# Repacking of the score matmul operands (K, Q and a new K correction tile) in the latent-attention phase

A Trainium2 kernel in Tile, reviewed for correctness before it was run.

## The reference

~~~python
import math
import jax
import jax.numpy as jnp
from jax import lax
import numpy as np
D_MODEL = 1024
BATCH = 1
SEQ = 512
DEPTH = 1
DEC_BATCH = 1
DEC_SEQ = 2048
PAST_LEN = 128
HEAD_DIM = 64
A_HEADS = D_MODEL // 128
A_KV_HEADS = 2
A_GROUP = A_HEADS // A_KV_HEADS
A_WIDTH = A_HEADS * HEAD_DIM
A_KV_WIDTH = A_KV_HEADS * HEAD_DIM
WINDOW = 128
BLOCK = 128
B_HEADS = D_MODEL // 128
Q_LORA = 3 * D_MODEL // 8
KV_LORA = D_MODEL // 4
NOPE_DIM = 64
ROPE_DIM = 32
V_DIM = 64
B_WIDTH = B_HEADS * V_DIM
ROPE_THETA = 10000.0
EPS = 1e-6
IN_WIDTHS = (A_WIDTH, A_KV_WIDTH, A_KV_WIDTH, A_WIDTH, Q_LORA, KV_LORA, ROPE_DIM, B_WIDTH, 2 * D_MODEL)
IN_SPLITS = tuple(sum(IN_WIDTHS[: i + 1]) for i in range(len(IN_WIDTHS) - 1))
D_IN = sum(IN_WIDTHS)
kernel_name = "hybrid_swa_mla_gated_encoder"
def rms_norm(x, gain):
    x32 = x.astype(jnp.float32)
    y = x32 * lax.rsqrt(jnp.mean(x32 * x32, axis=-1, keepdims=True) + EPS)
    return (y * gain.astype(jnp.float32)).astype(x.dtype)
def alibi_slopes(n):
    start = 2.0 ** (-8.0 / n)
    return start ** jnp.arange(1, n + 1, dtype=jnp.float32)
def rope_tables(S, dtype):
    inv = 1.0 / (ROPE_THETA ** (jnp.arange(0, ROPE_DIM, 2, dtype=jnp.float32) / ROPE_DIM))
    ang = jnp.arange(S, dtype=jnp.float32)[:, None] * inv[None, :]
    return jnp.cos(ang).astype(dtype), jnp.sin(ang).astype(dtype)
def apply_rope(x, cos, sin):
    x1, x2 = jnp.split(x, 2, axis=-1)
    return jnp.concatenate([x1 * cos - x2 * sin, x1 * sin + x2 * cos], axis=-1)
def windowed_gqa(q, k, v, sink):
    B, S, _ = q.shape
    nb = S // BLOCK
    q = q.reshape(B, nb, BLOCK, A_KV_HEADS, A_GROUP, HEAD_DIM) * (HEAD_DIM ** -0.5)
    pad = ((0, 0), (BLOCK, BLOCK), (0, 0), (0, 0))
    kp = jnp.pad(k.reshape(B, S, A_KV_HEADS, HEAD_DIM), pad).reshape(B, nb + 2, BLOCK, A_KV_HEADS, HEAD_DIM)
    vp = jnp.pad(v.reshape(B, S, A_KV_HEADS, HEAD_DIM), pad).reshape(B, nb + 2, BLOCK, A_KV_HEADS, HEAD_DIM)
    kb = jnp.concatenate([kp[:, :-2], kp[:, 1:-1], kp[:, 2:]], axis=2)
    vb = jnp.concatenate([vp[:, :-2], vp[:, 1:-1], vp[:, 2:]], axis=2)
    s = jnp.einsum("bnqhgd,bnkhd->bnhgqk", q, kb).astype(jnp.float32)
    qi = jnp.arange(BLOCK)
    kj = jnp.arange(3 * BLOCK)
    rel = kj[None, :] - BLOCK - qi[:, None]
    kpos = jnp.arange(nb)[:, None] * BLOCK - BLOCK + kj[None, :]
    valid = (jnp.abs(rel) <= WINDOW)[None] & ((kpos >= 0) & (kpos < S))[:, None, :]
    dist = jnp.abs(rel).astype(jnp.float32)
    bias = (-alibi_slopes(A_HEADS)[:, None, None] * dist[None]).reshape(A_KV_HEADS, A_GROUP, BLOCK, 3 * BLOCK)
    s = jnp.where(valid[None, :, None, None], s + bias[None, None], -1e30)
    sink_l = sink.astype(jnp.float32).reshape(A_KV_HEADS, A_GROUP)[None, None, :, :, None, None]
    m = jnp.maximum(jnp.max(s, axis=-1, keepdims=True), sink_l)
    p = jnp.exp(s - m)
    denom = jnp.sum(p, axis=-1, keepdims=True) + jnp.exp(sink_l - m)
    p = (p / denom).astype(vb.dtype)
    o = jnp.einsum("bnhgqk,bnkhd->bnqhgd", p, vb)
    return o.reshape(B, S, A_WIDTH)
def mla(cq, ckv, kr, g_q, w_uq, g_kv, w_ukv):
    B, S, _ = cq.shape
    nb = S // BLOCK
    q = (rms_norm(cq, g_q) @ w_uq).reshape(B, S, B_HEADS, NOPE_DIM + ROPE_DIM)
    q_nope, q_rope = q[..., :NOPE_DIM], q[..., NOPE_DIM:]
    kv = (rms_norm(ckv, g_kv) @ w_ukv).reshape(B, S, B_HEADS, NOPE_DIM + V_DIM)
    k_nope, v = kv[..., :NOPE_DIM], kv[..., NOPE_DIM:]
    cos, sin = rope_tables(S, cq.dtype)
    q_rope = apply_rope(q_rope, cos[:, None, :], sin[:, None, :])
    k_rope = apply_rope(kr, cos, sin)
    scale = (NOPE_DIM + ROPE_DIM) ** -0.5
    q = jnp.concatenate([q_nope, q_rope], axis=-1) * scale
    k = jnp.concatenate([k_nope, jnp.broadcast_to(k_rope[:, :, None, :], (B, S, B_HEADS, ROPE_DIM))], axis=-1)
    qb = q.reshape(B, nb, BLOCK, B_HEADS, NOPE_DIM + ROPE_DIM).transpose(1, 0, 2, 3, 4)
    def attend(q_blk):
        s = jnp.einsum("bqhd,bkhd->bhqk", q_blk, k).astype(jnp.float32)
        p = jax.nn.softmax(s, axis=-1).astype(v.dtype)
        return jnp.einsum("bhqk,bkhd->bqhd", p, v)
    o = lax.map(attend, qb)
    return o.transpose(1, 0, 2, 3, 4).reshape(B, S, B_WIDTH)
def encoder_layer(x, c, w_ada, b_ada, g_norm, w_in, g_q, w_uq, g_kv, w_ukv, sink, w_oa, w_ob, w_out):
    mod = jax.nn.silu(c) @ w_ada + b_ada
    shift, scale, gate_res = jnp.split(mod, 3, axis=-1)
    h = rms_norm(x, g_norm) * (1.0 + scale[:, None, :]) + shift[:, None, :]
    proj = h @ w_in
    qa, ka, va, za, cq, ckv, kr, zb, gm = jnp.split(proj, IN_SPLITS, axis=-1)
    ya = windowed_gqa(qa, ka, va, sink) * jax.nn.silu(za)
    yb = mla(cq, ckv, kr, g_q, w_uq, g_kv, w_ukv) * jax.nn.silu(zb)
    ga, gb = jnp.split(jax.nn.sigmoid(gm), 2, axis=-1)
    merged = ga * (ya @ w_oa) + gb * (yb @ w_ob)
    return x + gate_res[:, None, :] * (merged @ w_out)
def setup_inputs(seed: int = 0) -> dict:
    key = jax.random.key(seed)
    ks = jax.random.split(key, 20)
    f32 = jnp.float32
    nrm = lambda k, shape, s: jax.random.normal(k, shape, f32) * s
    return {
        "x_prompt": nrm(ks[0], (BATCH, SEQ, D_MODEL), 1.0),
        "x_sample": nrm(ks[1], (DEC_BATCH, DEC_SEQ, D_MODEL), 1.0),
        "c_prompt": nrm(ks[2], (BATCH, D_MODEL), 1.0),
        "c_sample": nrm(ks[3], (DEC_BATCH, D_MODEL), 1.0),
        "w_ada": nrm(ks[4], (DEPTH, D_MODEL, 3 * D_MODEL), 0.5 * D_MODEL ** -0.5),
        "b_ada": nrm(ks[5], (DEPTH, 3 * D_MODEL), 0.01),
        "g_norm": 1.0 + nrm(ks[6], (DEPTH, D_MODEL), 0.01),
        "w_in": nrm(ks[7], (DEPTH, D_MODEL, D_IN), D_MODEL ** -0.5),
        "g_q": 1.0 + nrm(ks[8], (DEPTH, Q_LORA), 0.01),
        "w_uq": nrm(ks[9], (DEPTH, Q_LORA, B_HEADS * (NOPE_DIM + ROPE_DIM)), Q_LORA ** -0.5),
        "g_kv": 1.0 + nrm(ks[10], (DEPTH, KV_LORA), 0.01),
        "w_ukv": nrm(ks[11], (DEPTH, KV_LORA, B_HEADS * (NOPE_DIM + V_DIM)), KV_LORA ** -0.5),
        "sink": nrm(ks[12], (DEPTH, A_HEADS), 0.5),
        "w_oa": nrm(ks[13], (DEPTH, A_WIDTH, D_MODEL), A_WIDTH ** -0.5),
        "w_ob": nrm(ks[14], (DEPTH, B_WIDTH, D_MODEL), B_WIDTH ** -0.5),
        "w_out": nrm(ks[15], (DEPTH, D_MODEL, D_MODEL), D_MODEL ** -0.5),
        "g_final": 1.0 + nrm(ks[16], (D_MODEL,), 0.01),
    }
def reference(x_prompt, x_sample, c_prompt, c_sample, w_ada, b_ada, g_norm, w_in, g_q, w_uq, g_kv, w_ukv,
              sink, w_oa, w_ob, w_out, g_final):
    def trunk(x, c):
        for l in range(DEPTH):
            x = encoder_layer(x, c, w_ada[l], b_ada[l], g_norm[l], w_in[l], g_q[l], w_uq[l], g_kv[l], w_ukv[l],
                              sink[l], w_oa[l], w_ob[l], w_out[l])
        return rms_norm(x, g_final)
    y_prompt = trunk(x_prompt, c_prompt)
    y_sample = trunk(x_sample, c_sample)
    return (y_prompt, y_sample)
_drawn_inputs = setup_inputs
def setup_inputs(seed=0):
    import zlib
    import numpy as np
    out = dict(_drawn_inputs(seed))
    spreads = {}
    factors = {'b_ada': 8.0,
     'g_norm': 8.0,
     'g_q': 8.0,
     'w_uq': 6.105,
     'g_kv': 8.0,
     'sink': 8.0,
     'g_final': 5.716}
    for name, (base, spread) in spreads.items():
        noise = np.random.default_rng([zlib.crc32(name.encode()), seed]).standard_normal(out[name].shape)
        drawn = base * np.exp(spread * noise) if base else spread * noise
        out[name] = jnp.asarray(drawn.astype(out[name].dtype))
    for name, factor in factors.items():
        out[name] = (out[name] * factor).astype(out[name].dtype)
    return out
~~~

## The kernel before

This version passed the check below.

Parts that the change does not touch are left out, as marked.

~~~python
import math
from contextlib import ExitStack
import concourse.bass as bass
import concourse.tile as tile
from concourse import mybir
from concourse.masks import make_identity
from concourse._compat import with_exitstack
F32 = mybir.dt.float32
F32R = mybir.dt.float32r
BF16 = mybir.dt.bfloat16
AF = mybir.ActivationFunctionType
ALU = mybir.AluOpType
AX = mybir.AxisListType
PSUM = bass.MemoryType.PSUM
DRAM = bass.MemoryType.DRAM
P = 128
D = 1024
KD = D // P
T = 512
NS = 4
NC = 5
HA = 8
HB = 8
EPS = 1e-6
SB = 96.0 ** -0.5
COLS = ([j * 128 for j in range(5)] + [768 + j * 128 for j in range(4)] + [1952 + j * 128 for j in range(4)] +
        [2464 + j * 128 for j in range(16)])
C_QA, C_KA, C_VA, C_ZA, C_CQ, C_CKV, C_KR, C_ZB, C_GM = 0, 512, 640, 768, 1280, 1664, 1920, 1952, 2464
# ... lines 29 to 31 left out
def encoder(ctx: ExitStack, tc: tile.TileContext, x_prompt, x_sample, c_prompt, c_sample, b_ada, g_norm, g_q,
# ... lines 33 to 42 left out
    const = ctx.enter_context(tc.tile_pool(name="const", bufs=1))
    dram = ctx.enter_context(tc.tile_pool(name="dram", bufs=1, space=DRAM))
    pps = {}
    def psum(name, bufs):
        return tc.tile_pool(name=name, bufs=bufs, space=PSUM, reuse_waits="tile")
    def pa(name):
        return pps["a"].tile([P, 512], F32, name=name, tag="a")
    def px(tag, name):
        return pps["t" if tag == "t0" else "c"].tile([P, 512], F32, name=name, tag=tag)
    def pool(name, side="left"):
        return tc.tile_pool(name=name, bufs=1, side=side, reuse_waits="tile")
    ident = const.tile([P, P], F32, name="ident")
    make_identity(nc, ident)
    mhalf = const.tile([P, 8], F32, name="mhalf")
    nc.vector.memset(mhalf, -0.5)
    cols = const.tile([P, 48], F32, name="cols")
    acol = const.tile([P, 2, KD], F32, name="acol")
    bcol = const.tile([P, 2, KD], F32, name="bcol")
    h_d = [[dram.tile([P, 2, T], F32, name=f"h_d{c}_{k}") for k in range(KD // 2)] for c in range(NC)]
    qn_d = [dram.tile([HB * 64, 2, T], F32, name=f"qn_d{c}") for c in range(NC)]
    qr_d = [dram.tile([HB * 32, 2, T], F32, name=f"qr_d{c}") for c in range(NC)]
    k_d = [dram.tile([HB, 64, 2, n * T], F32, name=f"k_d{n}") for n in (NS, 1)]
    kr_d = [dram.tile([32, 2, n * T], F32, name=f"kr_d{n}") for n in (NS, 1)]
    v_d = [dram.tile([HB, P, 4 * n, P], F32, name=f"v_d{n}") for n in (NS, 1)]
    qa_d = [dram.tile([P, 4, HA, P], F32, name=f"qa_d{c}") for c in range(NC)]
    ka_d = [dram.tile([P, 2, 2, T], F32, name=f"ka_d{c}") for c in range(NC)]
    va_d = [dram.tile([P, 4, 2, P], F32, name=f"va_d{c}") for c in range(NC)]
    ya_d = [dram.tile([4, P, T], F32, name=f"ya_d{c}") for c in range(NC)]
    o_d = [dram.tile([2, HB * 64, T], F32, name=f"o_d{c}") for c in range(NC)]
    sm_d = [dram.tile([HB, P, T], F32, name=f"sm_d{c}") for c in range(NC)]
    rd_d = [dram.tile([HB, T], F32, name=f"rd_d{c}") for c in range(NC)]
    rw_d = [dram.tile([HB, 4, P], F32, name=f"rw_d{c}") for c in range(NC)]
    gate_d = dram.tile([2, D], F32, name="gate_d")
    ones_d = dram.tile([P, 1024], F32, name="ones_d")
    def rstd(dst, ss, n, tp, nm, tag="rv"):
        v = tp.tile([P, 1], F32, name=f"v_{nm}", tag=tag, bufs=4)
# ... lines 79 to 85 left out
    def wload(tp, nm, loads, nr, tag="wr"):
        wr = tp.tile([P, 1024], F32, name=f"wr{nm}", tag=tag, bufs=nr)
# ... lines 88 to 90 left out
    def wsplit(tp, nm, n, loads, nr, nw, eng=None, wtag="wr", wr=None):
# ... lines 92 to 98 left out
        wh = tp.tile([P, 1024], F32R, name=f"wh{nm}", tag=th, bufs=nw)
        wl = tp.tile([P, 1024], F32R, name=f"wl{nm}", tag=tl_, bufs=nw)
        nc.scalar.copy(wh[:, :n], wr[:, :n])
        (eng or nc.gpsimd).tensor_tensor(out=wl[:, :n], in0=wr[:, :n], in1=f(wh[:, :n]), op=ALU.subtract)
        return wh, wl
    def w_cols(tp, nm, col, nr, nw, eng=None):
        return wsplit(tp, nm, 1024, [(lambda t: t, t_col[COLS.index(col)])], nr, nw, eng)
    def gemm_in(ps, w, H):
# ... lines 107 to 110 left out
    def attn_group(tp, nb, tags, mask, snk, c, bl, v):
        def tl(tag, shape, dt, name):
            return tp.tile(shape, dt, name=name, tag=tag, bufs=nb.get(tag, 2))
# ... lines 114 to 122 left out
        QA = tl("QA", [P, 4, P], F32R, f"QA{nm}")
        KA = tl("KA", [P, 2, 384], F32R, f"KA{nm}")
        VA = tl("VA", [P, 3, P], F32R, f"VA{nm}")
# ... lines 126 to 135 left out
        for i in range(4):
# ... lines 137 to 140 left out
            S = tl("S", [P, 384], F32, f"S{nm}_{i}")
# ... lines 142 to 156 left out
        for kt in range(nkt):
# ... lines 158 to 160 left out
            PT = tl("PT", [P, 2, 512], F32R, f"PT{nm}_{kt}")
# ... lines 162 to 172 left out
    A_B = {"S": 8, "KA": 2, "VA": 2, "QA": 2, "oh": 1, "ya": 1}
    def load_mask(tp):
        mask = tp.tile([P, HA, 384], BF16, name="mask")
        snk = tp.tile([P, HA], F32, name="snk")
# ... lines 177 to 179 left out
    with psum("ps1a", 4) as pps["a"], psum("ps1t", 1) as pps["t"], psum("ps1c", 1) as pps["c"], \
            pool("p1a", "left") as p1a, pool("p1", "left") as p1:
        env = {}
        NP = 2
        NH, WB = 20, 12
        def tl(tag, shape, dt, name, bufs):
            return p1.tile(shape, dt, name=name, tag=tag, bufs=bufs)
        def tr(tag, shape, dt, name, bufs):
            return env["pl1"].tile(shape, dt, name=name, tag=tag, bufs=bufs)
# ... lines 189 to 199 left out
        def load_x(c):
            xts = []
            for t in range(4):
                xt = tl("hh", [P, D], F32, f"x{c}_{t}", NH)
                nc.sync.dma_start(xt, x_rows(c, t))
                jk = p1a.tile([P, D], BF16, name=f"jx{c}_{t}", tag="junkx", bufs=1)
# ... lines 206 to 219 left out
        def h_tile(c, k, src, h32=None):
            g = 0 if c < NS else 1
            h32 = p1a.tile([P, T], F32, name=f"h32_{c}_{k}", tag="h32", bufs=3) if h32 is None else h32
# ... lines 223 to 229 left out
        pre = []
        def r_loads(t, w, k0, nk):
            return [(lambda d: d[:, 0:nk * w], t[:, k0 * w:(k0 + nk) * w])]
        NR, NW, EV = 3, 3, 6
        def first_max():
            K, Q = [], tl("hh", [P, 2, T], F32R, "qm", NH)
# ... lines 236 to 250 left out
            def close(c):
                ng = tl("ng", [P, 4], F32, f"ng_{c}", 2)
                nc.vector.tensor_reduce(out=ng, in_=m0[c], axis=AX.X, op=ALU.max, negate=True)
                pt = px("t1", f"mr{c}")
                nc.tensor.transpose(pt[0:4, 0:P], ng, ident)
                rw = tl("rw", [4, P], F32R, f"rw_{c}", 2)
                nc.scalar.copy(rw, pt[0:4, 0:P])
                nc.sync.dma_start(rw_d[c][0], f(rw))
            out = []
            for c in range(NP):
                out += [lambda c=c, i=i: step(c, i) for i in range(16)] + [lambda c=c: close(c)]
            return out
        def heads(c, C):
            g, cg = c // NS, c % NS
            blk0 = cg * 4
            cs = slice(cg * T, (cg + 1) * T)
            qrs = []
            def ps_of(name):
# ... lines 269 to 274 left out
            def qr_(t):
                ts = slice(t * P, (t + 1) * P)
                ps = ps_of(f"qr{c}_{t}")
                for k in range(3):
                    mm3(ps[:, 0:256], C[k][:, 0, ts], C[k][:, 1, ts], wuh[:, k, 512:768], wul[:, k, 512:768],
                        k == 0, k == 2)
                qs = tr("qs", [P, 8, 32], F32, f"qs{c}_{t}", 1)
                nc.scalar.activation(qs.rearrange("p h e -> p (h e)"), ps[:, 0:256], AF.Copy, scale=SB)
                qr = tr("qrr", [P, 8, 32], F32, f"qr{c}_{t}", 4)
                rope(qr, qs, 8, blk0 + t, f"q{c}_{t}")
                qrs.append(qr)
            def qn_(j):
                ps = ps_of(f"qn{c}_{j}")
                js = slice(j * P, (j + 1) * P)
                for k in range(3):
                    mm3(ps, wuh[:, k, js], wul[:, k, js], C[k][:, 0, :], C[k][:, 1, :], k == 0, k == 2)
                qn = ev_of(f"qn{c}_{j}")
                nc.scalar.activation(qn[:, 0, :], ps, AF.Copy, scale=SB)
                nc.vector.scalar_tensor_tensor(out=qn[:, 1, :], in0=ps, scalar=SB, in1=f(qn[:, 0, :]),
                                               op0=ALU.mult, op1=ALU.subtract)
                nc.sync.dma_start(qn_d[c][j * P:(j + 1) * P], f(qn))
            def kn_(j):
                ps = ps_of(f"kn{c}_{j}")
                js = slice(j * P, (j + 1) * P)
                for k in range(2):
                    mm3(ps, wkh[:, k, js], wkl[:, k, js], C[3 + k][:, 0, :], C[3 + k][:, 1, :], k == 0, k == 1)
                kn = ev_of(f"kn{c}_{j}")
                nc.scalar.copy(kn[:, 0, :], ps)
                nc.vector.tensor_tensor(out=kn[:, 1, :], in0=ps, in1=f(kn[:, 0, :]), op=ALU.subtract)
                nc.sync.dma_start(k_d[g][2 * j:2 * j + 2, :, :, cs], f(kn))
            def v_(t):
                ts = slice(t * P, (t + 1) * P)
                ps = ps_of(f"v{c}_{t}")
                for k in range(2):
# ... lines 309 to 311 left out
                pv = ps.rearrange("p (h e) -> p h e", e=64)
                nc.scalar.copy(vt[:, :, 64:128], pv)
                nc.vector.tensor_tensor(out=vt[:, :, 0:64], in0=pv, in1=f(vt[:, :, 64:128]), op=ALU.subtract)
                nc.sync.dma_start(v_d[g][:, :, 4 * cg + t, :].rearrange("h p e -> p h e"), f(vt))
            def qrt_(i):
                pt = ps_of(f"qrt{c}_{i}")
                for t in range(4):
                    nc.tensor.transpose(pt[:, t * P:(t + 1) * P],
                                        qrs[t][:, 4 * i:4 * i + 4, :].rearrange("p h e -> p (h e)"), ident)
                qt = ev_of(f"qt{c}_{i}")
                nc.scalar.copy(qt[:, 0, :], pt)
                nc.vector.tensor_tensor(out=qt[:, 1, :], in0=pt, in1=f(qt[:, 0, :]), op=ALU.subtract)
                nc.sync.dma_start(qr_d[c][i * P:(i + 1) * P], f(qt))
            out = []
            for j in range(4):
                out += [(qr_, j), (kn_, j), (qn_, j), (v_, j)]
            return [lambda fn=fn, j=j: fn(j) for fn, j in out + [(qrt_, 0), (qrt_, 1)]]
        def chunk(c, H, nxt):
            blk0 = (c % NS) * 4
            g, cg = c // NS, c % NS
            cs = slice(cg * T, (cg + 1) * T)
            def ka_():
                ps = pa(f"ka{c}")
                gemm_in(ps, w_cols(p1a, f"ka{c}", C_KA, NR, NW), H)
                ka = tr("ev", [P, 2, T], F32R, f"ka{c}", EV)
                nc.scalar.copy(ka[:, 0, :], ps)
                nc.vector.tensor_tensor(out=ka[:, 1, :], in0=ps, in1=f(ka[:, 0, :]), op=ALU.subtract)
                for v in range(2):
# ... lines 340 to 346 left out
            def first(n):
                for fn in fm[:n]:
                    fn()
                del fm[:n]
            lates = {"a": [min(3 * k // 2, len(late)) for k in range(KD + 1)],
                     "b": [min(12 + 3 * k // 4, len(late)) for k in range(KD + 1)]}
            cns = [tr("cn", [P, 640], F32, f"cn{c}_{t}", 4) for t in range(4)]
            def round_(nm, groups, w, src, tail):
                pss = [pa(f"tk{nm}{c}_{t}") for t in range(4)]
                for k0, nk in groups:
                    wh, wl = wsplit(p1a, f"{nm}{c}_{k0}", nk * w,
                                    r_loads(src, w, k0, nk), NR, NW, wr=pre.pop(0) if pre else None)
                    for kk in range(nk):
                        k = k0 + kk
                        ws = slice(kk * w, (kk + 1) * w)
                        for t in range(4):
                            ts = slice(t * P, (t + 1) * P)
                            mm3(pss[t][:, 0:w], H[k][:, 0, ts], H[k][:, 1, ts], wh[:, ws], wl[:, ws], k == 0,
                                k == KD - 1)
# ... lines 366 to 370 left out
            def norm_c(t, ps, n, dst, nm):
                jk = p1a.tile([P, D], BF16, name=f"jk{nm}{c}_{t}", tag="junkx", bufs=1)
# ... lines 373 to 378 left out
            def tail_a(t, ps):
# ... lines 380 to 382 left out
                pva = ps[:, 0:128].rearrange("p (v e) -> p v e", v=2)
                nc.scalar.copy(va[:, :, 0:64], pva)
                nc.vector.tensor_tensor(out=va[:, :, 64:128], in0=pva, in1=f(va[:, :, 0:64]), op=ALU.subtract)
                if t == 3:
# ... lines 387 to 398 left out
            def tail_b(t, ps):
                kt = p1a.tile([P, 1, 32], F32, name=f"kt{c}_{t}", tag="kt", bufs=4)
                nc.scalar.copy(kt[:, 0, :], ps[:, 256:288])
                norm_c(t, ps[:, 0:256], 256, cns[t][:, 384:640], "ckv")
                kr = p1a.tile([P, 1, 32], F32, name=f"kr{c}_{t}", tag="kr", bufs=4)
                rope(kr, kt, 1, blk0 + t, f"k{c}_{t}")
                krs.append(kr)
            round_("b", [(0, 3), (3, 3), (6, 2)], 288, t_b, tail_b)
            if c == 0:
# ... lines 408 to 424 left out
            C = []
            for j in range(5):
                pt = px(tt(c, j), f"ct{c}_{j}")
                for t in range(4):
                    nc.tensor.transpose(pt[:, t * P:(t + 1) * P], cns[t][:, j * P:(j + 1) * P], ident)
                ct = tl("hh", [P, 2, T], F32R, f"ct{c}_{j}", NH)
                nc.scalar.copy(ct[:, 0, :], pt)
                nc.vector.tensor_tensor(out=ct[:, 1, :], in0=pt, in1=f(ct[:, 0, :]), op=ALU.subtract)
                C.append(ct)
            pt = px("t0", f"krt{c}")
            for t in range(4):
                nc.tensor.transpose(pt[0:32, t * P:(t + 1) * P], krs[t][:, 0, :], ident)
            krt = tr("ev", [P, 2, T], F32R, f"krt{c}", EV)[0:32]
            nc.scalar.copy(krt[:, 0, :], pt[0:32, :])
            nc.vector.tensor_tensor(out=krt[:, 1, :], in0=pt[0:32, :], in1=f(krt[:, 0, :]), op=ALU.subtract)
            nc.sync.dma_start(kr_d[g][:, :, cs], f(krt))
            env["late"] = heads(c, C)
            if c == NC - 1:
# ... lines 443 to 449 left out
        with pool("p0", "right") as p0:
            rows = p0.tile([48, P], F32, name="rows")
# ... lines 452 to 459 left out
            crow = p0.tile([16, P], F32, name="crow")
# ... lines 461 to 464 left out
            pt = px("t0", "pt_cols")
            nc.tensor.transpose(pt[:, 0:48], rows, ident[0:48, 0:48])
            nc.vector.tensor_copy(cols, pt[:, 0:48])
            sc = cols[:, 0:16].rearrange("p (g k) -> p k g", g=2)
            XT = []
            for k in range(KD):
# ... lines 471 to 473 left out
                if k % 2:
                    nc.scalar.copy(xt2[:, 1], pt)
                else:
                    nc.vector.tensor_copy(xt2[:, 0], pt)
                XT.append(xt2[:, k % 2])
            H = []
            mod = p0.tile([98, 256], F32, name="mod")
            nc.vector.memset(mod, 0.0)
            fold = p0.tile([98, 4], F32, name="fold")
# ... lines 483 to 485 left out
            for q in range(4):
                pm = px(("t2", "t3")[q % 2], f"pm{q}")
                for k in range(0, KD, 2):
                    wa = p0.tile([P, 2, 2, 256], F32, name=f"wa{q}_{k}", tag="wa", bufs=WB)
                    nc.sync.dma_start(wa.rearrange("p i s n -> p (i s n)"), t_mod[q, k // 2])
                    for i in range(2):
                        for n in range(2):
                            r = 32 * (2 * i + n)
                            nc.tensor.matmul(pm[r:r + 2, 0:256], sc[:, k + i, :], wa[:, i, n, :], start=(k == 0),
                                             stop=(k == KD - 2))
                if q < 2:
                    pre.append(wload(p1a, f"a0_{2 * q}", r_loads(t_a, 512, 2 * q, 2), NR))
                for i in range(4):
                    r = 32 * i
                    if i % 2:
                        nc.scalar.copy(mod[r:r + 2], pm[r:r + 2, 0:256])
                    else:
                        nc.vector.tensor_copy(mod[r:r + 2], pm[r:r + 2, 0:256])
                pc = px("t1", f"pc{q}")
                for i in range(2):
                    nc.tensor.matmul(pc[:, 4 * i:4 * i + 4], mod[:, i * P:(i + 1) * P], fold, start=True, stop=True)
                pmv = pc[:, 0:8].rearrange("p (n s) -> p s n", s=4)
                ks = slice(2 * q, 2 * q + 2)
                for g in range(2):
                    nc.vector.tensor_tensor(out=bcol[:, g, ks], in0=pmv[:, g], in1=cols[:, 24 + 2 * q:26 + 2 * q],
                                            op=ALU.add)
                    nc.vector.tensor_tensor(out=acol[:, g, ks], in0=pmv[:, 2 + g],
                                            in1=cols[:, 32 + 2 * q:34 + 2 * q], op=ALU.add)
                    nc.vector.scalar_tensor_tensor(out=acol[:, g, ks], in0=acol[:, g, ks], scalar=1.0,
                                                   in1=cols[:, 16 + 2 * q:18 + 2 * q], op0=ALU.add, op1=ALU.mult)
                h2 = tl("hh", [P, 2, T], F32, f"h2_{q}", NH)
                for k in range(2 * q, 2 * q + 2):
                    H.append(h_tile(0, k, XT[k], h2[:, k % 2]))
        def up_weights():
            def scaled(hi, lo, src, col):
                nc.scalar.activation(hi, src, AF.Copy, scale=col)
                nc.vector.scalar_tensor_tensor(out=lo, in0=src, scalar=col, in1=f(hi), op0=ALU.mult, op1=ALU.subtract)
            for k in range(3):
                wr = tl("hh", [P, 1024], F32, f"wur{k}", NH)[:, 0:768]
# ... lines 525 to 530 left out
                wr = tl("hh", [P, 1024], F32, f"wkr{k}", NH)
                nc.sync.dma_start(wr, w_ukv[k * P:(k + 1) * P, :])
                wv = wr.rearrange("p (h s e) -> p s h e", s=2, e=64)
                for q in range(2):
                    scaled(wkh[:, k, q * 512:(q + 1) * 512].rearrange("p (h e) -> p h e", e=64),
                           wkl[:, k, q * 512:(q + 1) * 512].rearrange("p (h e) -> p h e", e=64), wv[:, q],
                           cols[:, 43 + k:44 + k])
        with pool("p1w", "right") as pw, pool("p1l", "right") as pl1:
            wuh = pw.tile([P, 3, 768], F32R, name="wuh")
            wul = pw.tile([P, 3, 768], F32R, name="wul")
            wkh = pw.tile([P, 2, 1024], F32R, name="wkh")
            wkl = pw.tile([P, 2, 1024], F32R, name="wkl")
            env["pl1"] = pl1
            cosd = tl("cosd", [P, 16, 16], F32, "cosd", 1)
            sind = tl("sind", [P, 16, 16], F32, "sind", 1)
            for c in range(NC):
                issue["w"] = nc.scalar
                H = chunk(c, H, c + 1 if c + 1 < NC else None)
                issue["w"] = nc.sync
                if c == 1:
                    on = tr("ev", [P, 1024], F32, "on", EV)
                    nc.gpsimd.memset(on, 1.0)
                    nc.sync.dma_start(ones_d, on)
    p3r = ctx.enter_context(pool("p3r", "right"))
    NR = 3
    def fetch_h(c, k, st):
        st[k] = p3r.tile([P, 2, T], F32, name=f"hr{c}_{k}", tag="wr", bufs=NR)
        nc.sync.dma_start(st[k], h_d[c][k // 2])
    def load_h(c, k, H, st):
        if k % 2 == 0 and k not in st:
            fetch_h(c, k, st)
        hr = st[k // 2 * 2][:, k % 2, :]
        hh = p3r.tile([P, 2, T], F32R, name=f"H{c}_{k}", tag="H", bufs=8)
        nc.scalar.copy(hh[:, 0, :], hr)
        nc.vector.tensor_tensor(out=hh[:, 1, :], in0=hr, in1=f(hh[:, 0, :]), op=ALU.subtract)
        H.append(hh)
    with psum("ps2s", 2) as pss, psum("ps2v", 1) as ps2v, psum("ps2", 1) as ps2, pool("p2k") as pk, pool("p2q") as pq, pool("p2a") as p2a, \
            pool("p2") as p2:
        NK = {0: 4 * NS, 1: 4}
        KT, VT = {0: [], 1: []}, {0: [], 1: []}
        def k_tile(g, i, tp):
            nk = NK[g]
            KT[g].append(tp.tile([97, 2, nk * P], F32R, name=f"K{g}_{i}"))
            nc.sync.dma_start(f(KT[g][i][96:97, 0, :]),
                              ones_d[0:nk // 8 or 1, 0:min(nk * P, 1024)].rearrange("(o a) b -> o (a b)", o=1))
            nc.sync.dma_start(f(KT[g][i][64:96]), kr_d[g])
        def v_tile(g, i, tp):
            VT[g].append(tp.tile([P, NK[g], P], F32R, name=f"V{g}_{i}"))
        def load_k(g, h):
            nc.sync.dma_start(f(KT[g][h % 2][0:64]), k_d[g][h])
        def load_v(g, h):
            nc.sync.dma_start(f(VT[g][h % 2]), v_d[g][h])
        class Item:
            def __init__(self, g, h, c):
                self.g, self.h, self.c, self.n, self.nm = g, h, c, NK[g] // 2, f"{c}_{h}"
                self.ph, self.pl, self.pf = [], [], []
        def q_load(it):
            nm = it.nm
            it.Q = pq.tile([97, 2, T], F32R, name=f"Q{nm}", tag="Q", bufs=4)
            nc.sync.dma_start(f(it.Q[0:64]), qn_d[it.c][it.h * 64:(it.h + 1) * 64])
            nc.sync.dma_start(f(it.Q[64:96]), qr_d[it.c][it.h * 32:(it.h + 1) * 32])
            it.mx = pq.tile([P, 4, 2], F32, name=f"mx{nm}", tag="mx", bufs=5)
            it.ng = pq.tile([P, 4], F32, name=f"ng{nm}", tag="ng", bufs=5)
        def mp_mm(it, i):
            K, Q = KT[it.g][it.h % 2], it.Q
            ps = ps2.tile([P, 2, T], F32, name=f"mp{it.nm}_{i}", tag="mp")
            for j in range(2):
                qt, kc = divmod(2 * i + j, it.n // 2)
                nc.tensor.matmul(ps[:, j, :], Q[0:96, 0, qt * P:(qt + 1) * P], K[0:96, 0, kc * T:(kc + 1) * T],
                                 start=True, stop=True)
            it.mp = ps
        def mp_red(it, i):
            if it.g == 0:
                nc.vector.tensor_reduce(out=it.mx[:, i // 2, i % 2:i % 2 + 1], in_=it.mp.rearrange("p a b -> p (a b)"),
                                        axis=AX.X, op=ALU.max)
            else:
                nc.vector.tensor_reduce(out=it.ng[:, 2 * i:2 * i + 2], in_=it.mp, axis=AX.X, op=ALU.max, negate=True)
            if it.g == 0 and i == it.n - 1:
                nc.vector.tensor_reduce(out=it.ng, in_=it.mx, axis=AX.X, op=ALU.max, negate=True)
        def row_mm(it):
            it.rp = ps2.tile([P, 2, T], F32, name=f"mt{it.nm}", tag="mp")[:, 0, :]
            if it in items[:ND]:
                for q in range(4):
                    nc.tensor.transpose(it.rp[0:1, q * P:(q + 1) * P], it.ng[:, q:q + 1], ident)
            else:
                nc.tensor.transpose(it.rp[0:4, 0:P], it.ng, ident)
        def row_copy(it):
            if it in items[:ND]:
                nc.scalar.copy(it.Q[96:97, 0, :], it.rp[0:1, :])
                return
            rw = pq.tile([4, P], F32R, name=f"rw{it.nm}", tag="rw", bufs=2)
            nc.scalar.copy(rw, it.rp[0:4, 0:P])
            nc.sync.dma_start(rw_d[it.c][it.h], f(rw))
            row_load(it)
        def row_load(it):
            nc.sync.dma_start(f(it.Q[96:97, 0, :]), rw_d[it.c][it.h].rearrange("(o a) b -> o (a b)", o=1))
        def s_mm(it, p):
            K, Q, nm = KT[it.g][it.h % 2], it.Q, it.nm
            ps = pss.tile([P, 2, T], F32, name=f"s{nm}_{p}", tag="s")
            for j in range(2):
                ks = slice((2 * p + j) * P, (2 * p + j + 1) * P)
                nc.tensor.matmul(ps[:, j, :], K[0:97, 0, ks], Q[0:97, 0, :], start=True, stop=False)
                nc.tensor.matmul(ps[:, j, :], K[0:96, 1, ks], Q[0:96, 0, :], start=False, stop=False)
                nc.tensor.matmul(ps[:, j, :], K[0:96, 0, ks], Q[0:96, 1, :], start=False, stop=True)
            it.s = ps
        def s_exp(it, p, u):
            nm = it.nm
            ph = p2.tile([P, 2, T], F32R, name=f"ph{nm}_{p}", tag="ph", bufs=3)
            pf = p2.tile([P, 2, T], F32, name=f"pf{nm}_{p}", tag="pf", bufs=3)
            nc.scalar.activation(ph, it.s, AF.Exp)
            nc.scalar.activation(pf, it.s, AF.Exp)
            run(u, "oc")
            it.ph.append(ph)
            it.pf.append(pf)
        def s_lo(it, p):
            pl = p2.tile([P, 2, T], F32R, name=f"pl{it.nm}_{p}", tag="pl", bufs=2)
            nc.gpsimd.tensor_tensor(out=pl, in0=it.pf[p], in1=f(it.ph[p]), op=ALU.subtract)
            it.pl.append(pl)
        def s_sum(it, p):
            pf = it.pf[p]
            if p == 0:
                it.acc = ps2.tile([P, T], F32, name=f"ac{it.nm}", tag="acc")
                nc.vector.tensor_tensor(out=it.acc, in0=pf[:, 0], in1=pf[:, 1], op=ALU.add)
                return
            last = p == it.n - 1
            if last:
                sm = p2.tile([P, T], F32, name=f"sm{it.nm}", tag="sm", bufs=2)
            for j in range(2):
                nc.vector.tensor_tensor(out=sm if last and j else it.acc, in0=it.acc, in1=pf[:, j], op=ALU.add)
            if last:
                nc.sync.dma_start(sm_d[it.c][it.h], sm)
        def v_mm(it, p):
            V = VT[it.g][it.h % 2]
            if p == 0:
                it.a = ps2v.tile([P, T], F32, name=f"a{it.nm}", tag="av")
            last = p == it.n - 1
            for w in ("lo", "hi") if last else ("hi", "lo"):
                for j in range(2):
                    if w == "hi":
                        nc.tensor.matmul(it.a, V[:, 2 * p + j, :], it.ph[p][:, j, :], start=(p == 0 and j == 0),
                                         stop=last and j == 1)
                    else:
                        nc.tensor.matmul(it.a[0:64, :], V[:, 2 * p + j, 64:128], it.pl[p][:, j, :], start=False,
                                         stop=False)
        def o_copy(it):
            o = p2.tile([P, T], F32, name=f"o{it.nm}", tag="o", bufs=1)
            nc.scalar.copy(o, it.a)
            for i in range(2):
                nc.sync.dma_start(o_d[it.c][i, it.h * 64:(it.h + 1) * 64, :], o[i * 64:(i + 1) * 64, :])
        items = [Item(int(c == NS), h, c) for h in range(HB) for c in ((0,1,2,4,3) if h == 0 else (0, 1, NS, 2, 3))]
        LA, LQ, ND = 2, 4, 5
        MANUAL = {nc.tensor.engine, nc.scalar.engine, nc.vector.engine, nc.gpsimd.engine}
# ... lines 683 to 694 left out
        def at(u, slot, fn):
            ev.setdefault((u, slot), []).append(fn)
        def run(u, slot):
            for w in ev.pop((u, slot), []):
# ... lines 699 to 701 left out
        free = len(units)
        todo = [n for n, it in enumerate(items) if it.h or it.c >= NP]
        for n in reversed(todo):
            for i in range(items[n].n - 1, -1, -1):
                free = min(free - 1, start[n] - (2 if n < ND else 4))
                slot[n][i] = max(free, 0)
        used = [0] * len(units)
# ... lines 709 to 714 left out
        for n, it in enumerate(items):
# ... lines 716 to 730 left out
            for p in range(it.n):
                u = u0 + p
                at(u, "s", lambda it=it, p=p: s_mm(it, p))
                at(u, "exp", lambda it=it, p=p, u=u: s_exp(it, p, u))
                at(u, "lo", lambda it=it, p=p: s_lo(it, p))
                at(u, "sum", lambda it=it, p=p: s_sum(it, p))
                at(u + LA, "v", lambda it=it, p=p: v_mm(it, p))
            e = u0 + it.n
            at(e - 1 + LA, "oc", lambda it=it: o_copy(it))
        SLOTS = ["load", "s", "row", "v", "mp", "rowc", "red", "exp", "oc", "lo", "mp2", "red2", "sum", "h"]
        H0, st, W0 = [], {}, []
        for k in range(KD):
            at(230 + 2 * k, "h", lambda k=k: load_h(0, k, H0, st))
            if k % 2 == 0:
                at(220 + 2 * k, "h", lambda k=k: fetch_h(0, k, st))
        at(230 + 2 * KD, "h", lambda: W0.append(w_cols(p3r, "z0_1_0", C_ZB, NR, [(p3r, 1)], nc.vector)))
        neg = sorted({u for u, _ in ev if u < 0})
        k_tile(0, 1, p2a)
# ... lines 749 to 760 left out
    with psum("ps3a", 4) as pps["a"], psum("ps3t", 1) as pps["t"], psum("ps3c", 1) as pps["c"], pool("p3c") as p3c, pool("p3y") as p3y, pool("p3l") as p3, \
            pool("p3s", "right") as p3s:
        NW, NT = [(p3s, 2), (p3s, 2), (p3r, 1)], 6
        p3m = load_mask(p3)
        A_T = {"s": ["t0", "t3"], "pt": ["t1"], "acc": "t2"}
        gf = p3c.tile([P, D], F32, name="gf")
        nc.sync.dma_start(gf, g_final.partition_broadcast(P))
        AQ = 2
        pick = p3c.tile([P, P], F32R, name="pick")
        nc.vector.memset(f(pick), 0.0)
        nc.vector.memset(f(pick[:, 63:64]), 1.0)
        def gates(j, acc):
            pg = pa(f"pg{j}")
            was = [wload(p3c, f"g{k}", [(lambda t: t, t_gate[k])], 2, "r") for k in (j, j + 1)]
            for i in range(2):
                for n in range(2):
                    q = 32 * (2 * i + n)
                    nc.tensor.matmul(pg[q:q + 2, :], sc[:, j + i, :], was[i][:, n * 512:(n + 1) * 512], start=True,
                                     stop=True)
            for q in range(4):
                ns = slice(q % 2 * 512, (q % 2 + 1) * 512)
                nc.vector.tensor_tensor(out=acc[:, ns], in0=pg[32 * q:32 * q + 2, :], in1=acc[:, ns], op=ALU.add)
            if j + 2 == KD:
# ... lines 784 to 786 left out
        def inv_den(c):
            ps = pa(f"den{c}")
            for j in range(HB // 2):
                w = wsplit(p3r, f"sm{c}_{j}", 1024, [(lambda t: t.rearrange("p (h n) -> p h n", n=T),
                                                      sm_d[c][2 * j:2 * j + 2].rearrange("h p n -> p h n"))], NR, NW)
                for i in range(2):
                    h = 2 * j + i
                    for q in range(2):
                        nc.tensor.matmul(ps[0:64, :], pick[:, 63 - h:127 - h], w[q][:, i * T:(i + 1) * T],
                                         start=(h == 0 and q == 0), stop=(h == HB - 1 and q == 1))
            dn = p3.tile([HB, T], F32, name=f"rd{c}", tag="rd", bufs=1)
# ... lines 798 to 800 left out
        H = H0
        for c in range(NC):
            g = 0 if c < NS else 1
            Y, G, M = [[], []], [], []
            def zb(br):
                for j in range(4):
                    nm = f"{c}_{br}_{j}"
                    o = p3y.tile([P, T], F32, name=f"ob{nm}", tag="tmp", bufs=NT)
                    if br == 1:
                        dn = p3y.tile([P, T], F32, name=f"dn{nm}", tag="tmp", bufs=NT)
                        oh = p3y.tile([P, T], F32, name=f"oh{nm}", tag="tmp", bufs=NT)
# ... lines 812 to 822 left out
                    th = p3y.tile([P, T], F32, name=f"zt{nm}", tag="tmp", bufs=NT)
# ... lines 824 to 826 left out
                    y = p3y.tile([P, 2, T], F32R, name=f"Y{nm}", tag="Y", bufs=8)
                    nc.scalar.activation(y[:, 0, :], th, AF.Copy, scale=0.5)
                    nc.vector.scalar_tensor_tensor(out=y[:, 1, :], in0=th, scalar=0.5, in1=f(y[:, 0, :]), op0=ALU.mult,
                                                   op1=ALU.subtract)
                    Y[br].append(y)
            def w_out_branch(br, j):
                src = t_oa if br == 0 else t_ob
# ... lines 834 to 846 left out
            for j in range(KD):
                if AQ + 1 + j < KD:
                    a_group(c, AQ + 1 + j)
                G.append(p3.tile([P, 2, T], F32, name=f"G{c}_{j}", tag="M", bufs=8))
# ... lines 851 to 857 left out
                if c == 0 and j % 2 == 0:
                    if j == 0:
                        acc = p3c.tile([P, D], F32, name="acc", tag="gate", bufs=1)[0:2]
# ... lines 861 to 865 left out
            for j in range(KD):
                if j % 2 == 0:
                    w = w_out_branch(0, j)
                branch_out(0, j, w)
                tp, tg = (p3, "M") if j else (p3y, "Y") if c + 1 < NC else (p3c, "r")
                m = tp.tile([P, 2, T], F32R, name=f"M{c}_{j}", tag=tg, bufs=2 if tg == "r" else 8)
                mt = p3y.tile([P, T], F32, name=f"mt{c}_{j}", tag="tmp", bufs=NT)
                nc.gpsimd.tensor_tensor(out=mt, in0=G[j][:, 0, :], in1=G[j][:, 1, :], op=ALU.add)
                nc.scalar.activation(m[:, 0, :], mt, AF.Copy, scale=0.5)
                nc.vector.scalar_tensor_tensor(out=m[:, 1, :], in0=mt, scalar=0.5, in1=f(m[:, 0, :]), op0=ALU.mult,
                                               op1=ALU.subtract)
                M.append(m)
            if c in (0, NS):
                gate = p3c.tile([P, D], F32, name=f"gate{g}", tag="gate", bufs=1)
                nc.sync.dma_start(gate, gate_d[g, :].partition_broadcast(P))
            rts = []
            for t in range(4):
                tp, tg = (p3y, "Y") if c + 1 < NC else (p3r, "H")
                rt = tp.tile([P, D], F32, name=f"r{c}_{t}", tag=tg, bufs=8)
                nc.sync.dma_start(rt, x_rows(c, t))
                rts.append(rt)
            s4 = p3.tile([P, 4, 2], F32, name=f"s4{c}", tag="s4", bufs=2)
            def out_mm(ps, t, k2, w):
                ts = slice(t * P, (t + 1) * P)
                for kk in range(2):
                    k, ws = 2 * k2 + kk, slice(kk * 512, (kk + 1) * 512)
                    mm3(ps, M[k][:, 0, ts], M[k][:, 1, ts], w[0][:, ws], w[1][:, ws], k == 0, k == KD - 1)
            def out_tail(t, n, eng):
                ns = slice(n * 512, (n + 1) * 512)
                tt = p3y.tile([P, T], F32, name=f"ot{c}_{n}_{t}", tag="tmp", bufs=NT)
                nc.vector.tensor_tensor(out=tt, in0=pss[t], in1=gate[:, ns], op=ALU.mult)
                eng.tensor_tensor(out=rts[t][:, ns], in0=rts[t][:, ns], in1=tt, op=ALU.add)
                nc.scalar.activation(tt, rts[t][:, ns], AF.Square, accum_out=s4[:, t, n:n + 1])
            def finish(t):
                rs = p3.tile([P, 1], F32, name=f"rso{c}_{t}", tag="rso", bufs=4)
                ss = p3.tile([P, 1], F32, name=f"sso{c}_{t}", tag="sso", bufs=4)
# ... lines 902 to 905 left out
            for n in range(2):
                ns = slice(n * 512, (n + 1) * 512)
                if c + 1 < NC:
                    for j in range(n * AQ // 2, (n + 1) * AQ // 2):
# ... lines 910 to 913 left out
                for k2 in range(4):
                    ws.append(wsplit(p3r, f"w{c}_{n}_{k2}", 1024, [
                        (lambda t: t, t_out[n, k2])], *((8, [(p3y, 8)], nc.vector if k2 % 2 else None, "Y") if last else (NR, NW))))
                    if not last:
# ... lines 918 to 930 left out
_INS = ['x_prompt', 'x_sample', 'c_prompt', 'c_sample', 'b_ada', 'g_norm', 'g_q', 'w_uq', 'g_kv', 'w_ukv', 'sink',
        'g_final']
_OUTS = [((1, 512, 1024), 'float32'), ((1, 2048, 1024), 'float32')]
# ... lines 934 to 968 left out
def kernel(**inputs):
# ... lines 970 to 979 left out
    for name, a in feeds:
        arrays[f"in_{name}_dram"] = a
        args.append(nc.dram_tensor(f"in_{name}_dram", a.shape, _mybir.dt.from_np(a.dtype), kind="ExternalInput").ap())
    for i, (shape, dtype) in enumerate(_OUTS):
        dt = _mybir.dt.from_np(_np.dtype(dtype))
        args.append(nc.dram_tensor(f"out_{i}_dram", shape, dt, kind="ExternalOutput").ap())
# ... lines 986 to 990 left out
~~~

## The change

The score product is a sum of hi·hi, lo·hi and hi·lo terms over 96 rows, plus a row that subtracts the maximum. The old form spends three 96- or 97-row matmuls on each key tile. The new form packs the terms into two full 128-row matmuls, leaving only the rope low part and the maximum row. That remainder has 33 rows, so the remainders of two key tiles sit at partitions 0 and 64 and are issued as a row-tiled pair into separate PSUM banks.

~~~diff
--- before.py
+++ after.py
@@ -566,30 +566,45 @@
         H.append(hh)
     with psum("ps2s", 2) as pss, psum("ps2v", 1) as ps2v, psum("ps2", 1) as ps2, pool("p2k") as pk, pool("p2q") as pq, pool("p2a") as p2a, \
             pool("p2") as p2:
         NK = {0: 4 * NS, 1: 4}
-        KT, VT = {0: [], 1: []}, {0: [], 1: []}
+        KT, VT, KC = {0: [], 1: []}, {0: [], 1: []}, {}
         def k_tile(g, i, tp):
             nk = NK[g]
-            KT[g].append(tp.tile([97, 2, nk * P], F32R, name=f"K{g}_{i}"))
-            nc.sync.dma_start(f(KT[g][i][96:97, 0, :]),
-                              ones_d[0:nk // 8 or 1, 0:min(nk * P, 1024)].rearrange("(o a) b -> o (a b)", o=1))
-            nc.sync.dma_start(f(KT[g][i][64:96]), kr_d[g])
+            KT[g].append(tp.tile([P, 2, nk * P], F32R, name=f"K{g}_{i}"))
+            for r in (64, 96):
+                nc.sync.dma_start(f(KT[g][i][r:r + 32, 0, :]), kr_d[g][:, 0, :])
+            if i == 0:
+                kc = tp.tile([97, nk // 2, P], F32R, name=f"KC{g}")
+                lo = kr_d[g][:, 1, :].rearrange("p (a s n) -> p s a n", s=2, n=P)
+                for s in range(2):
+                    nc.sync.dma_start(f(kc[64 * s:64 * s + 32]), lo[:, s])
+                    nc.sync.dma_start(f(kc[64 * s + 32:64 * s + 33]).rearrange("o a n -> o (a n)"),
+                                      ones_d[0:1, 0:nk // 2 * P])
+                KC[g] = kc
         def v_tile(g, i, tp):
             VT[g].append(tp.tile([P, NK[g], P], F32R, name=f"V{g}_{i}"))
         def load_k(g, h):
-            nc.sync.dma_start(f(KT[g][h % 2][0:64]), k_d[g][h])
+            K = KT[g][h % 2]
+            nc.sync.dma_start(f(K[0:64, 0, :]), k_d[g][h][:, 0, :])
+            nc.sync.dma_start(f(K[0:64, 1, :]), k_d[g][h][:, 0, :])
+            nc.sync.dma_start(f(K[64:128, 1, :]), k_d[g][h][:, 1, :])
         def load_v(g, h):
             nc.sync.dma_start(f(VT[g][h % 2]), v_d[g][h])
         class Item:
             def __init__(self, g, h, c):
                 self.g, self.h, self.c, self.n, self.nm = g, h, c, NK[g] // 2, f"{c}_{h}"
                 self.ph, self.pl, self.pf = [], [], []
         def q_load(it):
             nm = it.nm
-            it.Q = pq.tile([97, 2, T], F32R, name=f"Q{nm}", tag="Q", bufs=4)
-            nc.sync.dma_start(f(it.Q[0:64]), qn_d[it.c][it.h * 64:(it.h + 1) * 64])
-            nc.sync.dma_start(f(it.Q[64:96]), qr_d[it.c][it.h * 32:(it.h + 1) * 32])
+            it.Q = pq.tile([P, 3, T], F32R, name=f"Q{nm}", tag="Q", bufs=4)
+            qn, qr = qn_d[it.c][it.h * 64:(it.h + 1) * 64], qr_d[it.c][it.h * 32:(it.h + 1) * 32]
+            nc.sync.dma_start(f(it.Q[0:64, 0:2]), qn)
+            nc.sync.dma_start(f(it.Q[64:128, 1]), qn[:, 0])
+            nc.sync.dma_start(f(it.Q[64:96, 0]), qr[:, 0])
+            nc.sync.dma_start(f(it.Q[96:128, 0]), qr[:, 1])
+            for r in (0, 64):
+                nc.sync.dma_start(f(it.Q[r:r + 32, 2]), qr[:, 0])
             it.mx = pq.tile([P, 4, 2], F32, name=f"mx{nm}", tag="mx", bufs=5)
             it.ng = pq.tile([P, 4], F32, name=f"ng{nm}", tag="ng", bufs=5)
         def mp_mm(it, i):
             K, Q = KT[it.g][it.h % 2], it.Q
@@ -615,24 +630,28 @@
             else:
                 nc.tensor.transpose(it.rp[0:4, 0:P], it.ng, ident)
         def row_copy(it):
             if it in items[:ND]:
-                nc.scalar.copy(it.Q[96:97, 0, :], it.rp[0:1, :])
+                nc.scalar.copy(it.Q[32:33, 2, :], it.rp[0:1, :])
+                nc.scalar.copy(it.Q[96:97, 2, :], it.rp[0:1, :])
                 return
             rw = pq.tile([4, P], F32R, name=f"rw{it.nm}", tag="rw", bufs=2)
             nc.scalar.copy(rw, it.rp[0:4, 0:P])
             nc.sync.dma_start(rw_d[it.c][it.h], f(rw))
             row_load(it)
         def row_load(it):
-            nc.sync.dma_start(f(it.Q[96:97, 0, :]), rw_d[it.c][it.h].rearrange("(o a) b -> o (a b)", o=1))
+            for r in (32, 96):
+                nc.sync.dma_start(f(it.Q[r:r + 1, 2, :]), rw_d[it.c][it.h].rearrange("(o a) b -> o (a b)", o=1))
         def s_mm(it, p):
             K, Q, nm = KT[it.g][it.h % 2], it.Q, it.nm
             ps = pss.tile([P, 2, T], F32, name=f"s{nm}_{p}", tag="s")
             for j in range(2):
                 ks = slice((2 * p + j) * P, (2 * p + j + 1) * P)
-                nc.tensor.matmul(ps[:, j, :], K[0:97, 0, ks], Q[0:97, 0, :], start=True, stop=False)
-                nc.tensor.matmul(ps[:, j, :], K[0:96, 1, ks], Q[0:96, 0, :], start=False, stop=False)
-                nc.tensor.matmul(ps[:, j, :], K[0:96, 0, ks], Q[0:96, 1, :], start=False, stop=True)
+                nc.tensor.matmul(ps[:, j, :], K[:, 0, ks], Q[:, 0, :], start=True, stop=False)
+                nc.tensor.matmul(ps[:, j, :], K[:, 1, ks], Q[:, 1, :], start=False, stop=False)
+            for j in range(2):
+                r = slice(64 * j, 64 * j + 33)
+                nc.tensor.matmul(ps[:, j, :], KC[it.g][r, p, :], Q[r, 2, :], start=False, stop=True)
             it.s = ps
         def s_exp(it, p, u):
             nm = it.nm
             ph = p2.tile([P, 2, T], F32R, name=f"ph{nm}_{p}", tag="ph", bufs=3)
~~~

## The check

The check is the build for the chip, then a run in the instruction-level simulator with its race detector on. The run must end, and the outputs must be finite and agree with the reference within bounds. The ways it can end:

A. it passes
B. a data race: two accesses to the same memory (SBUF, PSUM or DRAM) that nothing orders, a PSUM bank conflict among them
C. a semaphore race: a wait that different increments can meet, or an increment or clear that is not ordered with a wait and can change what the wait sees
D. deadlock or hang: instructions wait on each other for ever, whether the build finds the cycle, the simulator stops, or the run times out
E. NaN or inf turns up in an output or on the way
F. wrong values: finite, but they differ from the reference by more than the check allows
G. a read of memory that was never written or still holds another tile's data, or an access out of bounds
H. the build refuses the kernel: no space, an operand or instruction that the hardware rules do not allow, or a check of the builder such as low-precision accumulation
I. the chip stops the program with an error

## The review, before the run

**Algebra of the terms.**
- K slab 0 holds nope-hi in rows 0:64, and rope-hi in both 64:96 and 96:128. Q slab 0 holds qn-hi, qr-hi and qr-lo. The product gives nope hi·hi, rope hi·hi and rope hi·lo.
- K slab 1 holds nope-hi in 0:64 and nope-lo in 64:128, against qn-lo and qn-hi. That gives both nope cross terms.
- `KC` rows 0:32 or 64:96 hold rope-lo against qr-hi. Rows 32 and 96 hold ones against the negated maximum.
- These are the same six products and the same shift as before, each present once.

**KC indexing.** The view `"p (a s n) -> p s a n"` with s=2, n=128 puts column (2a+s)·128+n at [s, a, n]. The reader takes `KC[it.g][r, p, :]` with `r = slice(64 * j, 64 * j + 33)`, so a=p and s=j. This agrees with `ks = slice((2 * p + j) * P, ...)`. The ones source has nk//2·128 = 1024 columns for g=0 and 256 for g=1, inside `ones_d` [128, 1024].

**Uninitialised reads.**
- All 128 rows of K slabs 0 and 1 are written by `k_tile` and `load_k`.
- All 128 rows of Q slabs 0 and 1 are written by `q_load`.
- Q slab 2 and `KC` leave rows 33:64 unwritten, and Q slab 2 also 97:128. The reads cover only 0:33 and 64:97.
- `mp_mm` still reads `[0:96, 0]`, which keeps its old meaning in both tiles.

**Maximum row.** Both producers were moved. `row_copy` writes rows 32 and 96 of slab 2 for three of the first five items, and `row_load` writes the same two rows by DMA for the rest. Rows 32 and 96 do not overlap the qr-hi DMAs on 0:32 and 64:96. The PSUM source is partition 0 and the destination starts are 32-aligned.

**Reuse in flight.**
- `KC` depends only on the group, because the rope key is shared by all heads. It is never rewritten, so one tile per group suffices although K has two.
- `load_k` rewrites K[0:64, 0] and all of slab 1. The constant rope rows K[64:128, 0] are left alone.
- The rewrite of K for head h+2 waits on readers of head h through the tracked tile dependency, as before.
- `k_tile` indexes `KT[g][i]` right after an append, so i=0 must precede i=1. `KC[g]` therefore exists before any s_mm of that group.

**PSUM.**
- `ps` is [128, 2, 512] fp32, one bank per j.
- Each bank gets one `start=True`, then two accumulating matmuls. Holding bank 0 open while bank 1 starts is safe, because the Trainium skill's PSUM page says the first matmul of a group clears bits only in its own bank.
- The same page says row tiles colliding in one bank and quadrant raise an error. The 33-row pair writes bank j, so the two never share a bank.
- Bank count is unchanged: 4 + 1 + 2 + 1 = 8.

**SBUF space per partition.**
- `p3r` takes 12 (wr) + 32 (H) + 8 (one wh, one wl) = 52 KiB.
- K and V take 32 + 16 + 8 + 4 = 60 KiB.
- Q grows from 16 to 24 KiB, plus about 1.4 KiB of small tiles.
- `p2` takes 12 + 12 + 8 + 4 + 2 = 38 KiB.
- `KC` adds 4 + 1 KiB, and constants about 1 KiB.
- The total is near 181 KiB, against roughly 208 KiB usable by the skill's SBUF page.

**Numerics.** The maximum is now subtracted last, so PSUM briefly holds raw scores. At magnitudes of a thousand or two, an fp32 step is about 1e-4, which is a small relative error in a probability. The shift cancels because numerator and denominator use the same exponentials.

**Ordering and hang.** Q keeps four buffers and the event slots are unchanged. The extra DMAs go on the same sync queue in the same places. No new backward wait appears. The extra ACT copy in `row_copy` stays in its old slot.

**Least trusted place.** `KC[it.g][r, p, :], Q[r, 2, :]` is a float32r matmul on partitions 64:97, the first row-offset float32r matmul visible here. Both operands start at 64, 33 rows fit the 64-row half, and the output starts at partition 0. These meet the alignment rule for a row tile. What remains is a possible float32r-specific restriction in the builder, or hidden allocations in the omitted lines.

Chances: A 84%, B 3%, C 1%, D 2%, E 1%, F 2%, G 1%, H 5%, I 1%.

Forecast: A

## The result

The version passed the check. It also gave the right result on a Trainium2 chip.

## Which parts matter

Each of these was run through the same check:

- the change without its part at lines 589 to 591 (from `it.Q = pq.tile([97, 2, T], F32R, name=f"Q{nm}", tag="Q", bufs=4)`) of the kernel before: was refused by the build ("IndexError: index 2 for dimension 1 is out of range [0, 2) for [97, 2, 512]. Note bass does not support negative indexing. /   line 1001, in kernel: encoder(tc, *args) /   line 703, in encoder: row_load(it)")
- the change without its part at lines 632 to 634 (from `nc.tensor.matmul(ps[:, j, :], K[0:97, 0, ks], Q[0:97, 0, :], start=Tru`) of the kernel before: produced NaN or inf ("NonfiniteError: dt.float32@s0_0_0_5489_set:[[1024, 128], [1, 1024]]_acted has 58783 nonfinite elements, 44.847869873046875%")

## Why

**The six products and the shift are all still there.** The old score needed nope and rope, each as hi·hi, lo·hi and hi·lo, minus the row maximum.
- `K[:, 0, ks]` against `Q[:, 0, :]` gives nope hi·hi in rows 0:64, rope hi·hi in 64:96, and rope-hi of K with rope-low of Q in 96:128.
- `K[:, 1, ks]` against `Q[:, 1, :]` gives nope-hi with qn-low in rows 0:64 and nope-low with qn-hi in rows 64:128.
- `KC[it.g][r, p, :]` against `Q[r, 2, :]` gives rope-low with qr-hi, plus ones times the negated maximum.

Loading `qr[:, 0]` instead of `qr[:, 1]` into `Q[96:128, 0]` would double one term and lose another. That is not run.

**Layout and instruction have to change together, and the two partial runs show it.** With the old `q_load`, the build stopped with index 2 out of range for `[97, 2, 512]`, reached through `row_load(it)`: the maximum row now lives in slab 2.

With the old three matmuls over the new tiles, the run gave nonfinite values. All the rows those matmuls read are written, so memory that was never written does not explain it. Row 96 of K slab 0 now holds rope data in place of ones, and row 96 of Q slab 0 holds rope-low data. The maximum is therefore no longer subtracted, and the nope hi·hi part is added twice. Overflow in `AF.Exp` is the likely step; the message names only the tensor `s0_0_0_5489_set` with `_acted`.

**Which half of KC belongs to which key tile.** `"p (a s n) -> p s a n"` puts even key tiles at s=0 (partitions 0:32) and odd ones at s=1 (64:96). The reader takes j at `64 * j` with index p, which is key tile 2p+j, the same tile as `ks`. Swapping s would give finite wrong scores (not run).

**The maximum reaches both halves.** For three of the items in `items[:ND]`, `row_copy` writes rows 32 and 96 from one PSUM row. `row_load` does `for r in (32, 96)` from one DRAM row. If only one row were written, the other half of the pair would read an unwritten row in `Q[r, 2, :]` (not run).

**Unwritten rows stay unread.** `KC` is 97 rows high with rows 33:64 never written, and Q slab 2 has the same gap. The slice stops after 33 rows. A rounder `64 * j + 64` would take in the gap (not run).

**PSUM.** Each j owns one 2 KiB bank of the `[P, 2, T]` tile, with one `start=True` per bank. The remainders come after both opening matmuls and go to different banks. Putting both remainders in one bank would invite a row-tile collision (not run).

**Reuse.** `KC` holds only the low part of the rope key and ones, which do not depend on the head, so `load_k` never rewrites it. `load_k` also leaves K[64:128, 0] alone. The rewritten K rows and the four Q buffers are ordered by the same tile tracking as before.

**What the evidence does not settle.** No run isolates the bank split, the KC ordering or the later subtraction of the maximum. The event tables and the calls of `k_tile` for the first tiles lie partly in omitted lines. Nothing shown says whether the new form is faster.

## On a chip

The check counts a PSUM bank conflict as a data race, but nothing shown says whether it models the two remainder matmuls, on row tiles at partitions 0 and 64, overlapping in time; the Trainium skill's page "PSUM — Partial Sum Buffer" says row tiles that write one bank and quadrant raise an error or give silently wrong sums. The code gives them separate banks, and the chip run gave the right result. Nothing shown from that run concerns speed.

## The review in hindsight

The forecast was right. The deciding step was the term-by-term account of the three slabs, ending in "These are the same six products and the same shift as before, each present once", joined to the check that "The reads cover only 0:33 and 64:97". The run with the old matmuls shows that the new layout does not work with the old reads, and the run with the old `q_load` shows that the moved maximum row needs slab 2.

The place named as least trusted, the float32r matmul on partitions 64:97, was accepted by the build, and the chip run that contains it gave the right result.

One small flaw is in the numerics: "At magnitudes of a thousand or two" is an estimate with no computation behind it, so the safety of subtracting the maximum last rested on an assumed scale. The passing run shows the accuracy was enough for this check, not that the scale was right.

## What to carry to other kernels

When matmul operands are repacked to fill the contraction rows, list each product of the old sum and find its row pair in the new tiles, including helper rows such as ones and a maximum. Check that every producer and every reader moved together: here one stale part broke the build and another gave nonfinite values. For remainders packed as row tiles, check that each slice stops at the written rows and that the paired outputs fall in different PSUM banks.
